# A change to a kernel

A Trainium2 kernel in Tile. Each change is traced through the code before it is run; then its result is given, and at the end why.

## The inputs

From the reference program:

~~~python
D_MODEL = 1024
BATCH = 1
SEQ = 256
DEPTH = 2
HEAD_DIM = 64
GDN_WIDTH = 3 * D_MODEL // 8
CONV_WIDTH = D_MODEL // 4
FOX_WIDTH = D_MODEL - GDN_WIDTH - CONV_WIDTH
MIX_WIDTH = GDN_WIDTH + CONV_WIDTH + FOX_WIDTH
GDN_HEADS = GDN_WIDTH // HEAD_DIM
FOX_HEADS = FOX_WIDTH // HEAD_DIM
GDN_SHORT_CONV = 4
GDN_CHUNK = 64
CONV_KERNEL = 31
FOX_BLOCK = 128
FFN_DENSE = ((8 * D_MODEL // 3 + 127) // 128) * 128
N_EXPERTS = 8
TOP_K = 2
FFN_EXPERT = 7 * D_MODEL // 2
MOE_BLOCK = 128
N_DENSE = (DEPTH + 1) // 2
N_MOE = DEPTH // 2
DEEPNORM_ALPHA = (2 * DEPTH) ** 0.25
DEEPNORM_BETA = (8 * DEPTH) ** -0.25
LN_EPS = 1e-5
NORM_EPS = 1e-6
IN_SIZES = (GDN_WIDTH, GDN_WIDTH, GDN_WIDTH, GDN_HEADS, GDN_HEADS, GDN_WIDTH,
            2 * CONV_WIDTH,
            FOX_WIDTH, FOX_WIDTH, FOX_WIDTH, FOX_HEADS)
IN_COLS = sum(IN_SIZES)
DEPTH_2 = 1
CHUNK = 64
Q_BLOCK = 128
A_HEADS = 8
A_HEAD_DIM = 64
A_WIDTH = A_HEADS * A_HEAD_DIM
IDX_HEADS = 4
IDX_DIM = 64
TOPK_MAX = 256
def setup_inputs(seed=0):
    out = dict(first_inputs(seed))
    for name, value in second_inputs(seed + 1).items():
        if name != "x":
            out[name + "_2"] = value
    return out
def setup_inputs(seed=0):
    import zlib
    import numpy as np
    out = dict(_drawn_inputs(seed))
    spreads = {}
    factors = {'gdn_norm_w': 3.026,
     'cnv_dw_b': 3.656,
     'cnv_ln_g': 3.473,
     'cnv_ln_b': 7.7,
     'ffn1_norm_2': 4.639,
     'mix_norm_2': 3.427,
     'a_q_gain_2': 8.0,
     'a_k_gain_2': 8.0,
     'ssm_lambda_re_2': 64.0,
     'ssm_lambda_im_2': 27.8,
     'ssm_log_dt_2': 30.232,
     'ssm_b_re_2': 39.816,
     'ssm_b_im_2': 40.448,
     'ssm_c_re_2': 40.36,
     'ssm_c_im_2': 39.4,
     'mem_norm_2': 8.0,
     'm_q_gain_2': 8.0,
     'm_k_gain_2': 8.0,
     'ffn2_norm_2': 7.118,
     'final_norm_2': 7.762,
     'rel_bias_2': 4.414}
    for name, (base, spread) in spreads.items():
        noise = np.random.default_rng([zlib.crc32(name.encode()), seed]).standard_normal(out[name].shape)
        drawn = base * np.exp(spread * noise) if base else spread * noise
        out[name] = jnp.asarray(drawn.astype(out[name].dtype))
    for name, factor in factors.items():
        out[name] = (out[name] * factor).astype(out[name].dtype)
    return out
~~~

## The kernel

This version passes the check below. Parts that the changes do not touch are left out, as marked.

~~~python
import math
from contextlib import ExitStack, contextmanager
import numpy as np
import concourse.bass as bass
import concourse.tile as tile
from concourse import mybir
F32 = mybir.dt.float32
F32R = mybir.dt.float32r
BF16 = mybir.dt.bfloat16
I32 = mybir.dt.int32
U32 = mybir.dt.uint32
AF = mybir.ActivationFunctionType
ALU = mybir.AluOpType
AX = mybir.AxisListType
LOGEXP, SILU, SIGMOID = "natural_log_exp_and_others", "silu_and_others", "sigmoid_and_others"
P = 128
D = 1024
KC = D // P
T = 256
# ... lines 20 to 30 left out
    same = (r // 64) == (c // 64)
# ... lines 32 to 70 left out
PCOLS2 = [("f1n", 8), ("mxn", 8), ("f2n", 8), ("men", 8), ("aqg", 1), ("akg", 1), ("mqg", 1), ("mkg", 1),
          ("sd", 2), ("lre", 8), ("lim", 8), ("ldt", 8), ("bre", 128), ("bim", 128), ("cre", 128), ("cim", 128)]
def offsets(cols):
    o, d = 0, {}
    for n, w in cols:
# ... lines 76 to 80 left out
class Net:
    def __init__(self, ctx, tc, A, dbg=None):
        self.tc, self.nc, self.A, self.ctx = tc, tc.nc, A, ctx
        self.dbg = dbg or {}
        nc = self.nc
        E = ctx.enter_context
        self.cp = E(tc.tile_pool(name="consts", bufs=1))
        self.raw = E(tc.tile_pool(name="raw", bufs=4))
        self.wp = E(tc.tile_pool(name="wp", bufs=3))
        self.ap = E(tc.tile_pool(name="act", bufs=1))
        self.dp = E(tc.tile_pool(name="dram", bufs=1, space=bass.MemoryType.DRAM))
# ... lines 92 to 103 left out
        self.bias_t, self.places = {}, [(self.raw, "raw")] * 4
        self.table(LOGEXP)
# ... lines 106 to 116 left out
    def bias(self, v):
        if v not in self.bias_t:
            t = self.cp.tile([P, 1], F32, name=f"bias{len(self.bias_t)}")
            self.nc.vector.memset(t, v)
            self.bias_t[v] = t
        return self.bias_t[v]
    def col1(self, n):
        o, w = OFF1[n]
        return self.p1[:, o:o + w]
    def col2(self, n):
        o, w = OFF2[n]
        return self.p2[:, o:o + w]
# ... lines 129 to 149 stand in the diff
        mm(out, lh, rl, start=False, stop=False, skip_group_check=True)
        mm(out, ll, rh, start=False, stop=stop, skip_group_check=True)
    @contextmanager
    def banks(self, **tags):
        with self.tc.tile_pool(name="ps", bufs=1, space=bass.MemoryType.PSUM) as pool:
            self.pp, self.tags = pool, tags
            yield
    def ps(self, tag, name):
        return self.pp.tile([P, 512], F32, name=f"{tag}_{name}", tag=tag, bufs=self.tags[tag])
    @staticmethod
    def weave(*gens):
        gens = [iter(g) for g in gens]
        while gens:
            for g in list(gens):
                try:
                    next(g)
                except StopIteration:
                    gens.remove(g)
# ... lines 168 to 176 stand in the diff
            wl = wl.rearrange("p (k c) -> p k c", k=8)
# ... lines 178 to 188 stand in the diff
            for t in range(2):
                for k in range(n):
                    s = slice(t * P, t * P + P)
                    self.mm3(ps[:, t, :cols], xh[:, k0 + k, s], xl[:, k0 + k, s], wh[:, k, :], wl[:, k, :],
                             k0 + k == 0 and t == 0, k0 + k == nk - 1)
            k0 += n
        return ps
    def proj_s(self, tag, src, xT, cols, sb):
        xh, xl = xT
        (wh, wl), = self.weights(src, 8 * cols)
        wh, wl = (w.rearrange("p (k c) -> p k c", c=cols) for w in (wh, wl))
        ps = self.ps("a", "pS")
        for k in range(8):
            self.mm3(ps[:cols, :T], wh[:, k, :], wl[:, k, :], xh[:, k, :], xl[:, k, :], k == 0, k == 7)
        self.nc.scalar.activation(sb, ps[:cols, :T], AF.Copy)
        ps = self.ps(tag, "pSt").rearrange("p (t n) -> p t n", t=2)
        for t in range(2):
            self.nc.tensor.transpose(ps[:, t, :cols], sb[:, t * P:t * P + P], self.ident[:cols, :cols])
        return ps[:, :, :cols]
    def split_t(self, tag, x, hl, kcs, gains=None, src0=0):
# ... lines 209 to 212 left out
        for b in range(0, len(kcs), step):
# ... lines 214 to 219 left out
            if gains is None:
                k0, n = sub[0], len(sub)
                src = ps[:, :n].rearrange("p k t n -> p k (t n)")
                nc.scalar.activation(hi[:, k0:k0 + n, :], src, AF.Copy)
                nc.vector.tensor_tensor(lo[:, k0:k0 + n, :], src, hi[:, k0:k0 + n, :].bitcast(F32), op=ALU.subtract)
            else:
                for i, kc in enumerate(sub):
                    src = ps[:, i].rearrange("p t n -> p (t n)")
                    g = gains[:, kc:kc + 1]
                    nc.scalar.activation(hi[:, kc, :], src, AF.Copy, scale=g)
                    nc.vector.scalar_tensor_tensor(lo[:, kc, :], src, g, hi[:, kc, :].bitcast(F32),
                                                   op0=ALU.mult, op1=ALU.subtract)
    def new_xT(self):
        return (self.ap.tile([P, 8, T], F32R, name="xTh"), self.ap.tile([P, 8, T], F32R, name="xTl"))
    def load_rows(self, t, name, r0, n):
        src = self.A[name]
        self.nc.gpsimd.dma_start(t[:, :n, :], bass.AP(tensor=src.tensor, offset=src.offset + r0 * D,
# ... lines 237 to 242 left out
    def sigmoid(self, t, src):
        S = self.nc.scalar
        S.activation(t, src, AF.Exp, scale=-1.0)
        S.activation(t, t, AF.Ln, bias=self.bias(1.0))
        return S.activation(t, t, AF.Exp, scale=-1.0)
    def table(self, name, after=None):
        if after is None:
            self.nc.scalar.preload_act_table_set(name)
        else:
            with self.tc.issue_after(after.ins):
                self.nc.scalar.preload_act_table_set(name)
    def ffn(self, fp, s1, s3, s2, xT, evac, spare=iter(())):
        nc = self.nc
        nj = F1 // 256
        acc = [self.ps("acc", f"acc{i}") for i in range(4)]
        def up(j):
            p1 = self.proj_a(s1(j), xT)
            p3 = self.proj_a(s3(j), xT)
            s = fp.tile([P, 2, T], F32, name="ffs", bufs=2)
            self.last = nc.scalar.activation(s, p1, AF.Silu)
# ... lines 263 to 265 left out
            nc.scalar.activation(hh, s, AF.Copy)
            nc.vector.tensor_tensor(hl, s, hh.bitcast(F32), op=ALU.subtract)
            return hh, hl
        def down(j, hh, hl):
            for k, (wh, wl) in enumerate(self.weights(s2(j))):
                for t in range(2):
                    for h in range(2):
                        ts, hs = slice(t * P, t * P + P), slice(h * 512, h * 512 + 512)
                        self.mm3(acc[2 * t + h], hh[:, k, ts], hl[:, k, ts], wh[:, hs], wl[:, hs],
# ... lines 275 to 285 left out
        self.table(LOGEXP, self.last)
        down(nj - 1, *prev)
        for t in range(2):
            for h in range(2):
                evac(t, h, acc[2 * t + h])
    def mixer1(self, l, x, xT):
        nc, A, ident = self.nc, self.A, self.ident
        V, S, PE = nc.vector, nc.scalar, nc.tensor
        wA, wB, wS = A["w_in_a"], A["w_in_b"], A["w_in_s"]
        mp = self.mp
        half = (slice(0, 64), slice(64, 128))
        def mm(out, lhsT, rhs, start=True, stop=True, **kw):
            PE.matmul(out, lhsT, rhs, start=bool(start), stop=bool(stop), skip_group_check=True, **kw)
# ... lines 299 to 303 left out
        ps = self.proj_s("g", wS[l], xT, 18, mp.tile([18, T], F32, name="projs", tag="rowf"))
# ... lines 305 to 308 left out
        S.activation(ay, ay, AF.Exp, scale=-1.0)
# ... lines 310 to 322 left out
        ps = self.ps("g", "cum").rearrange("p (t n) -> p t n", t=2)
# ... lines 324 to 335 left out
        ps = self.ps("g", "rows")
        for t in range(2):
            PE.transpose(ps[:18, t * P:t * P + P], cum[:, t, 0:18], ident)
        S.activation(rowf, ps[:18, :T], AF.Copy)
        S.activation(rows[:, 0, :], ps[:18, :T], AF.Copy)
        V.tensor_tensor(rows[:, 1, :], rowf, rows[:, 0, :].bitcast(F32), op=ALU.subtract)
# ... lines 342 to 346 left out
        V.tensor_tensor(kdc, gl, gc, op=ALU.subtract)
# ... lines 348 to 350 left out
        def conv4(out, ps, ct):
            w = cw[:, ct * 4:ct * 4 + 4]
            S.activation(out, ps, AF.Copy, scale=w[:, 3:4])
# ... lines 354 to 357 left out
        def pair_in(p):
            psj = self.proj_a(wA[l, p], xT)
# ... lines 360 to 365 left out
        E = {}
# ... lines 367 to 382 left out
        def pair_front(p):
            kq = kqs[p]
            sg = mp.tile([P, 2, T], F32, name="sg", bufs=3)
            S.activation(sg, kq, AF.Square)
# ... lines 387 to 412 left out
            for i in range(2):
# ... lines 414 to 418 left out
                S.activation(lb[:, 4 * p + 2 * i:4 * p + 2 * i + 2].rearrange("p i r c -> p (i r c)"), pl, AF.Copy)
# ... lines 420 to 431 left out
        def invert32(p):
# ... lines 433 to 454 left out
            for q in (0, 64):
# ... lines 456 to 458 left out
                S.activation(x5[hi], px[hi], AF.Copy)
            yield
            pu = self.ps("g", "u64")[:, :P].rearrange("p (i n) -> p i n", i=4)
            for q in (0, 64):
# ... lines 463 to 465 left out
                S.activation(tu[lo, :, 32:64], pu[lo], AF.Copy)
            yield
        def token_k(p):
# ... lines 469 to 472 left out
            pv = ps[:, :T].rearrange("p (t h d) -> p t h d", t=2, h=2)
            for dst, co in ((kbg[p], bege), (kd[p], kdc)):
                V.tensor_tensor(dst.rearrange("p t (h d) -> p t h d", h=2), pv,
# ... lines 476 to 495 left out
        def solve(p):
# ... lines 497 to 507 left out
            S.activation(ut[:, :, p * P:p * P + P], pu[:, :T].rearrange("p (t n) -> p t n", t=2), AF.Copy)
            for c in range(2):
                S.activation(wT[:, p, :].rearrange("p (t n) -> p t n", t=2)[:, :, half[c]],
                             pw[c][:, :P].rearrange("p (t n) -> p t n", t=2), AF.Copy)
# ... lines 512 to 517 left out
        def spare(c):
            names = TILES_A[2 * c:2 * c + 2]
            ps = self.proj_a(wA[l, c][:, :1024 * len(names)], xT, tiles=len(names))
            for i, n in enumerate(names):
                if n[0] == "v":
                    value(ps[:, i, :], int(n[1]))
                else:
                    S.activation({"b": glu[:, 0:2], "a": glu[:, 2:4], "f": foxqk[:, 0:3], "g": foxqk[:, 3:6]}[n[0]][:, int(n[1]), :],
                                 ps[:, i, :], AF.Copy)
# ... lines 527 to 537 left out
        def fox():
# ... lines 539 to 541 left out
            ps = self.proj_b(wB[l, 0], xT)
            S.activation(fv[:, :, 0:256], ps, AF.Copy)
            yield
            ps = self.proj_b(wB[l, 1], xT)
            S.activation(fv[:, :, 256:384], ps[:, :, 0:128], AF.Copy)
            S.activation(gate[:, :, 0:128], ps[:, :, 128:256], AF.Copy)
            yield
            for t in range(2):
# ... lines 550 to 552 left out
                pr = mp.tile([P, 6, T], F32, name="fp")
                for hs in ((0, 2), (1, 3), (4,), (5,)):
# ... lines 555 to 565 left out
                    V.tensor_tensor(sx[:, 3, hv], cc[:, t, hv], sx[:, 3, hv], op=ALU.subtract)
# ... lines 567 to 572 left out
                for h0 in (0, 2, 4):
# ... lines 574 to 578 left out
                    S.activation(pT[h0][:, :, :t + 1, :], pt[:, :, :t + 1, :], AF.Copy)
# ... lines 580 to 597 left out
        def scan():
# ... lines 599 to 603 left out
            for j in range(4):
# ... lines 605 to 607 left out
                if j:
                    pv = self.ps("g", "ws")
                    for p in range(3):
                        mm(pv[r, p * P:p * P + P], wT[:, p, cs], st[:, p, :])
                    V.tensor_tensor(ut[r, t, :], ut[r, t, :], pv[r, :384], op=ALU.subtract)
# ... lines 613 to 633 left out
                S.activation(o_sb[r, t, :], po[r, :384], AF.Copy)
                yield
        cv, csq = mp.tile([P, 2, T], F32, name="ccv"), glu[:, 0:2, :]
        def conv():
# ... lines 638 to 659 left out
            S.activation(csq, cv, AF.Square)
# ... lines 661 to 673 left out
        def gates():
            gsg = late[3]
            ps = self.proj_b(wB[l, 2], xT)
            S.activation(gate[:, :, 128:384], ps, AF.Copy)
# ... lines 678 to 684 left out
        mT = self.new_xT()
        for c in range(2):
            g = msc[:, 3 + c:4 + c]
            S.activation(mT[0][:, 3 + c, :], cv[:, c, :], AF.Copy, scale=g)
            V.scalar_tensor_tensor(mT[1][:, 3 + c, :], cv[:, c, :], g, mT[0][:, 3 + c, :].bitcast(F32),
                                   op0=ALU.mult, op1=ALU.subtract)
        self.split_t("f", mixed, mT, range(5, 8), gains=msc, src0=3)
        for t in range(2):
            sq = late[3][:, t, :]
            S.activation(sq, o_sb[:, t, :], AF.Square)
            rs = mp.tile([P, 6], F32, name="ors", bufs=2)
            V.tensor_reduce(rs, sq.rearrange("p (h d) -> p h d", h=6), axis=AX.X, op=ALU.add)
            self.rsqrt(rs, rs, 1.0 / 64, 1e-6)
            V.tensor_tensor(sq.rearrange("p (h d) -> p h d", h=6), gate[:, t, :].rearrange("p (h d) -> p h d", h=6),
                            rs[:, :, None].to_broadcast([P, 6, 64]), op=ALU.mult)
            V.tensor_tensor(mixed[:, t, 0:384], sq, o_sb[:, t, :], op=ALU.mult)
        self.dump(f"mixed{l}", mixed)
        self.dump(f"cv{l}", cv)
        self.split_t("g", mixed, mT, range(0, 3), gains=msc, src0=0)
        r, st = x, self.new_stats()
        for c in range(4):
            ps = self.proj_b(A["w_out"][l, c], mT)
# ... lines 707 to 713 left out
    def layer_norm_T(self, tag, r, st, rows, n=4, silu=False):
        nc = self.nc
        mv, rs = self.ap.tile([P, 2, 2], F32, name="bnmv"), self.ap.tile([P, 2], F32, name="bnrs")
        for t in range(2):
            nc.vector.bn_aggr(out=mv[:, t, :], in_=st[:, t, :n, :])
        last = self.rsqrt(rs, mv[:, :, 1], 1.0, 1e-5)
        if silu:
            self.table(SILU, last)
        xT = self.new_xT()
        for h in range(2):
            s = slice(h * 512, h * 512 + 512)
            for t in range(2):
                nc.vector.scalar_tensor_tensor(r[:, t, s], r[:, t, s], mv[:, t, 0:1], rows[:, 0, s], op0=ALU.subtract, op1=ALU.mult)
# ... lines 727 to 729 left out
    def layer_norm_x(self, r, st, rows):
        nc = self.nc
        mv, rs = self.ap.tile([P, 2, 2], F32, name="bnmv"), self.ap.tile([P, 2], F32, name="bnrs")
        self.table(LOGEXP, nc.scalar.activation(rs, st[:, :, 0, 0], AF.Copy))
        for t in range(2):
            nc.vector.bn_aggr(out=mv[:, t, :], in_=st[:, t, :2, :])
        self.rsqrt(rs, mv[:, :, 1], 1.0, 1e-5)
        for t in range(2):
            nc.vector.scalar_tensor_tensor(r[:, t, :], r[:, t, :], mv[:, t, 0:1], rows[:, 0, :], op0=ALU.subtract, op1=ALU.mult)
# ... lines 739 to 741 left out
        xT = self.new_xT()
# ... lines 743 to 745 left out
        A, nc = self.A, self.nc
# ... lines 747 to 753 left out
    def moe(self, fp, x, xT):
        nc, A, ident = self.nc, self.A, self.ident
        V, S, PE = nc.vector, nc.scalar, nc.tensor
        ps = self.proj_s("t", A["router"], xT, NE, fp.tile([NE, T], F32, name="projs"))
# ... lines 758 to 769 left out
        ps = self.ps("t", "pos").rearrange("p (t n) -> p t n", t=2)
# ... lines 771 to 778 left out
        for t in range(2):
            S.activation(xh[:, t, :], x[:, t, :], AF.Copy)
            V.tensor_tensor(xl[:, t, :], x[:, t, :], xh[:, t, :].bitcast(F32), op=ALU.subtract)
# ... lines 782 to 785 left out
        def gather(e, g):
            g += [fp.tile([P, 8, 2 * P], F32R, name=f"xe{c}{e // 2 % 2}") for c in "hl"]
            for k in range(8):
                pg = self.ps("t", "gat").rearrange("p (a n) -> p a n", a=2)
                for a, src in enumerate((xh, xl)):
                    for t in range(2):
                        PE.matmul(pg[:, a, :], src[:, t, k * P:k * P + P], oh[:, t, e:e + 2, :],
                                  start=t == 0, stop=t == 1, skip_group_check=True)
                S.activation(g[0][:, k, :], pg[:, 0, :], AF.Copy)
                self.last = V.tensor_copy(g[1][:, k, :], pg[:, 1, :])
                yield
        def up(e, b, xe):
            o = slice((e % 2) * P, (e % 2) * P + P)
            pp = []
            for nm in ("moe_w1", "moe_w3"):
                ps = self.ps("a", "up")
                k0 = 0
                for c in range(2):
                    for wh, wl in self.weights(A[nm][e, b, c]):
                        for k in range(2):
                            s = slice(k * 512, k * 512 + 512)
                            self.mm3(ps, xe[0][:, k0, o], xe[1][:, k0, o], wh[:, s], wl[:, s], k0 == 0, k0 == 7)
                            k0 += 1
                pp.append(ps)
            s = fp.tile([P, 512], F32, name="mos", bufs=2)
            self.last = S.activation(s, pp[0], AF.Silu)
            V.tensor_tensor(s, s, pp[1], op=ALU.mult)
            return s
        def down(e, b, s, py):
# ... lines 815 to 819 left out
            S.activation(hh, ptv, AF.Copy)
            V.tensor_tensor(hl, ptv, hh.bitcast(F32), op=ALU.subtract)
            k = 0
            for c in range(2):
                for wh, wl in self.weights(A["moe_w2"][e, 2 * b + c]):
                    for h in range(2):
                        hs = slice(h * 512, h * 512 + 512)
                        self.mm3(py[h], hh[:, k, :], hl[:, k, :], wh[:, hs], wl[:, hs], b == 0 and k == 0, b == 6 and k == 3)
                    k += 1
        def combine(e, py):
            yh, yl = fp.tile([P, 2, D], F32R, name="y").rearrange("p a n -> a p n")
            for h in range(2):
                hs = slice(h * 512, h * 512 + 512)
                S.activation(yh[:, hs], py[h], AF.Copy)
                V.tensor_tensor(yl[:, hs], py[h], yh[:, hs].bitcast(F32), op=ALU.subtract)
            for t in range(2):
                for h in range(2):
# ... lines 837 to 840 left out
                    V.scalar_tensor_tensor(acc[:, t, hs], pc, gt[:, t, e:e + 1], acc[:, t, hs], op0=ALU.mult, op1=ALU.add)
        def places(e):
# ... lines 843 to 848 left out
            S.activation(ohT, pt, AF.Copy)
# ... lines 850 to 855 left out
        V.tensor_tensor(g[:, 0], m8[:, :, 1], m8[:, :, 0], op=ALU.subtract)
        self.table(SILU, S.activation(g[:, 1], g[:, 0], AF.Exp))
# ... lines 858 to 863 left out
        acc = x
        with self.tc.issue_after(self.last.ins):
            V.tensor_scalar(acc, x, ALPHA, None, op0=ALU.mult)
        steps, nxt = iter(()), []
        for e in range(NE):
            py = None
            for b in range(7):
                if (e, b) == (0, 1) or (e > 1 and e % 2 == 0 and b == 0):
                    more = [(fp, f"early{i}") for i in range(3)] + [(fp, "rows"), (self.ap, "xTh"), (self.ap, "xTl")] if not e else []
                    self.places = more + self.places + spares[1 - e // 2 % 2]
                if e % 2 and e + 1 < NE and b == 4:
                    self.places = [p for p in self.places if p not in spares[1 - e // 2 % 2]]
# ... lines 876 to 879 left out
                if prev is not None:
                    down(*prev)
                    if prev[1] == 6:
                        combine(prev[0], prev[3])
                next(steps, None)
                if e % 2 == 0 and b == 6:
                    ohT = places(e)
                if b == 0:
                    py = [self.ps("y", "y0"), self.ps("y", "y1")]
                prev = (e, b, s, py)
            if e % 2 and e + 1 < NE:
                for _ in steps:
# ... lines 892 to 899 stand in the diff
        mxf, mxi = fp.tile([P, 1], F32, name="mxf"), fp.tile([P, 1], I32, name="mxi")
        V.tensor_reduce(mxf, pc[:, :NE], axis=AX.X, op=ALU.max)
        V.tensor_copy(mxi, mxf)
        most = nc.values_load(mxi[0:1, 0:1], min_val=0, max_val=T)
        with self.tc.If(most > P):
            ecur = fp.tile([P, 1], F32, name="ecur")
            V.memset(ecur, 0.0)
            with self.tc.For_i(0, NE, 1) as e:
                one = fp.tile([P, 2, NE], F32, name="one")
                V.tensor_scalar(one[:, 0, :], iota[:, :NE], ecur, None, op0=ALU.is_equal)
                V.tensor_scalar(ecur, ecur, 1.0, None, op0=ALU.add)
                pe, ge = fp.tile([P, 2], F32, name="pe"), fp.tile([P, 2], F32, name="ge")
                for dst, src in ((pe, pos), (ge, gt)):
                    for t in range(2):
                        V.tensor_tensor(one[:, 1, :], one[:, 0, :], src[:, t, :], op=ALU.mult)
# ... lines 915 to 926 left out
                for k in range(8):
                    pg = self.ps("t", "g2")
                    for i in range(4):
                        src = (xh, xl)[i // 2].bitcast(F32)
                        PE.matmul(pg[:, :P], src[:, i % 2, k * P:k * P + P], o2[:, i % 2, :], start=i == 0, stop=i == 3)
                    V.tensor_copy(x2[:, k, :], pg[:, :P])
                y2 = fp.tile([P, D], F32, name="y2", tag="y")
                for b in range(7):
                    pp = []
                    for nm in ("moe_w1", "moe_w3"):
                        ps = self.ps("a", "up2")
                        for c in range(2):
                            w = self.raw.tile([P, 2048], F32, name="raw")
# ... lines 940 to 942 left out
                        pp.append(ps)
                    s2 = fp.tile([P, 512], F32, name="mos", bufs=2)
# ... lines 945 to 951 left out
                    for c in range(2):
                        w = self.raw.tile([P, 2048], F32, name="raw")
                        nc.sync.dma_start(w, A["moe_w2"][bass.ds(e, 1), 2 * b + c].rearrange("o p n -> (o p) n"))
                        for h in range(2):
                            py = self.ps("a", "y2")
                            hs = slice(h * 512, h * 512 + 512)
                            for k in range(2):
                                PE.matmul(py, h2[:, 2 * c + k, :], w[:, k * 1024 + h * 512:k * 1024 + h * 512 + 512], start=k == 0, stop=k == 1)
                            if b + c == 0:
                                V.tensor_scalar(y2[:, hs], py, g2, None, op0=ALU.mult)
                            else:
                                V.scalar_tensor_tensor(y2[:, hs], py, g2, y2[:, hs], op0=ALU.mult, op1=ALU.add)
                for t in range(2):
                    for h in range(2):
                        hs = slice(h * 512, h * 512 + 512)
# ... lines 967 to 973 stand in the diff
        xn = tp.tile([P, 2, D], F32, name="rmsx")
        for t in range(2):
            nc.scalar.activation(xn[:, t, :], x[:, t, :], AF.Square, accum_out=ss[:, t:t + 1])
        last = self.rsqrt(ss, ss, 1.0 / D, 1e-6)
        if silu:
            self.table(SILU, last)
        for t in range(2):
            nc.vector.tensor_scalar(xn[:, t, :], x[:, t, :], ss[:, t:t + 1], None, op0=ALU.mult)
        xT = self.new_xT()
        self.split_t(tag, xn, xT, range(8), gains=gains)
        return xT
    def ffn2(self, fp, i, x, final=None):
        A, nc = self.A, self.nc
        xT = self.rms_T("a", fp, x, self.col2(f"f{i}n"), silu=True)
        r = x
        def evac(t, h, ps):
            s = slice(h * 512, h * 512 + 512)
            nc.vector.scalar_tensor_tensor(r[:, t, s], ps, 0.5, x[:, t, s], op0=ALU.mult, op1=ALU.add)
# ... lines 992 to 1005 stand in the diff
        nc.vector.scalar_tensor_tensor(out, pv, gain, sq[:, :w], op0=ALU.mult, op1=ALU.mult)
    def discretize(self):
        nc, A = self.nc, self.A
        V, S = nc.vector, nc.scalar
        self.p2 = self.cp.tile([P, N2], F32, name="p2")
        nc.gpsimd.dma_start(self.p2, A["pcol2"])
        c2 = self.col2
        self.mag = self.cp.tile([P, 8], F32, name="mag")
        def sm(name):
            return self.cp.tile([P, 8], F32, name=name)
        lr, li = c2("lre"), c2("lim")
        dt, th, k, r, sn, cs, t1, t2 = (sm(f"s5_{i}") for i in range(8))
        S.activation(dt, c2("ldt"), AF.Exp)
# ... lines 1019 to 1033 left out
        self.table(LOGEXP, S.activation(cs, t1, AF.Sin))
        am, ai, den, fr, fi = (sm(f"s5_{i}") for i in range(8, 13))
        V.tensor_tensor(am, self.mag, cs, op=ALU.mult)
        V.tensor_scalar(am, am, -1.0, None, op0=ALU.add)
        V.tensor_tensor(ai, self.mag, sn, op=ALU.mult)
        V.tensor_tensor(t1, lr, lr, op=ALU.mult)
        V.tensor_tensor(t2, li, li, op=ALU.mult)
        V.tensor_tensor(den, t1, t2, op=ALU.add)
        V.reciprocal(den, den)
        V.tensor_tensor(t1, am, lr, op=ALU.mult)
        V.tensor_tensor(t2, ai, li, op=ALU.mult)
        V.tensor_tensor(fr, t1, t2, op=ALU.add)
        V.tensor_tensor(fr, fr, den, op=ALU.mult)
        V.tensor_tensor(t1, ai, lr, op=ALU.mult)
        V.tensor_tensor(t2, am, li, op=ALU.mult)
        V.tensor_tensor(fi, t1, t2, op=ALU.subtract)
# ... lines 1050 to 1061 stand in the diff
        kept = self.keep(tp)
        c2 = self.col2
        cs, sn, fr, fi = self.s5
        mem, xn = tp.tile([P, 2, D], F32, name="mem"), tp.tile([P, D], F32, name="memsq")
        nc.gpsimd.dma_start(mem, A["mem"])
        ss = tp.tile([P, 2], F32, name="memss")
        for t in range(2):
            last = S.activation(xn, mem[:, t, :], AF.Square, accum_out=ss[:, t:t + 1])
        self.table(LOGEXP, last)
        self.rsqrt(ss, ss, 1.0 / D, 1e-6)
        for t in range(2):
            V.tensor_scalar(mem[:, t, :], mem[:, t, :], ss[:, t:t + 1], None, op0=ALU.mult)
        yield
        mT = tuple(tp.tile([P, 8, T], F32R, name=f"memT{i}") for i in range(2))
# ... lines 1076 to 1086 stand in the diff
        nc.gpsimd.dma_start(bk, A["buckets"])
        ps = self.ps("a", "bv")
        PE.matmul(ps[:8, :], rb, bk, start=True, stop=True)
        bv = tp.tile([8, 512], F32, name="bv")
        V.tensor_copy(bv, ps[:8, :])
        self.biasd = self.dp.tile([8, T * 513], F32, name="biasd")
        for t in range(2):
            d = P * (1 - t)
            nc.gpsimd.dma_start(bass.AP(tensor=self.biasd.tensor, offset=self.biasd.offset + t * P * 513 + d, ap=[[T * 513, 8], [513, P], [1, 383]]),
                                bv[:, None, d:d + 383].to_broadcast([8, P, 383]))
        yield
        bre, bim = (c2(n).rearrange("p (s c) -> p s c", c=16) for n in ("bre", "bim"))
        frb, fib = (f[:, :, None].to_broadcast([P, 8, 16]) for f in (fr, fi))
        bb = tp.tile([P, 2, 8, 2, 16], F32, name="bb")
        V.memset(bb, 0.0)
        V.memset(self.cT, 0.0)
        t3, t4 = tp.tile([P, 8, 16], F32, name="t3s"), tp.tile([P, 8, 16], F32, name="t4s")
        for i, (p, q, op) in enumerate(((bre, bim, ALU.subtract), (bim, bre, ALU.add))):
# ... lines 1105 to 1109 left out
        for i in range(2):
            for hf in range(2):
                ps = self.ps("a", "bbT")
                PE.transpose(ps[:, :P], bb[:, i, 4 * hf:4 * hf + 4].rearrange("p s g c -> p (s g c)"), ident)
                V.tensor_copy(self.bbT[:, i, hf, :], ps[:, :P])
            yield
        cre, cim = (c2(n).rearrange("p (s c) -> p s c", c=16) for n in ("cre", "cim"))
        for g in range(2):
            pr = slice(g * 64, g * 64 + 64)
            V.tensor_copy(self.cT[pr, 0, :, g * 16:g * 16 + 16], cre[pr])
            V.tensor_scalar(self.cT[pr, 1, :, g * 16:g * 16 + 16], cim[pr], -1.0, None, op0=ALU.mult)
        tb = tp.tile([P, 2, 8, T], F32, name="tb")
# ... lines 1122 to 1126 left out
        e1, e2 = tp.tile([P, 8, P], F32, name="e1"), tp.tile([P, 8, P], F32, name="e2")
        n = 2
        while n < T:
            h = n // 2
            ch, sh = ct[:, :, h:h + 1], stb[:, :, h:h + 1]
            cn, sn_ = ct[:, :, n:n + 1], stb[:, :, n:n + 1]
            V.tensor_tensor(e1[:, :, 0:1], ch, ch, op=ALU.mult)
            V.tensor_tensor(e2[:, :, 0:1], sh, sh, op=ALU.mult)
            V.tensor_tensor(cn, e1[:, :, 0:1], e2[:, :, 0:1], op=ALU.subtract)
            V.scalar_tensor_tensor(sn_, ch, 2.0, sh, op0=ALU.mult, op1=ALU.mult)
            m = n - 1
            cb, sb = cn.to_broadcast([P, 8, m]), sn_.to_broadcast([P, 8, m])
            for dst, p, q, op in ((ct, cb, sb, ALU.subtract), (stb, sb, cb, ALU.add)):
                V.tensor_tensor(e1[:, :, :m], ct[:, :, 1:n], p, op=ALU.mult)
                V.tensor_tensor(e2[:, :, :m], stb[:, :, 1:n], q, op=ALU.mult)
                V.tensor_tensor(dst[:, :, n + 1:2 * n], e1[:, :, :m], e2[:, :, :m], op=op)
            n *= 2
# ... lines 1144 to 1156 stand in the diff
        def mm(out, lhsT, rhs, start=True, stop=True, **kw):
            PE.matmul(out, lhsT, rhs, start=bool(start), stop=bool(stop), skip_group_check=True, **kw)
        ki, qi = mp.tile([P, T], F32, name="ki"), mp.tile([P, 2, T], F32, name="qi")
        ka, qa = mp.tile([P, T], F32, name="ka"), mp.tile([P, 4, T], F32, name="qa")
        qm, us = mp.tile([P, 2, T], F32, name="qm"), mp.tile([P, 2, T], F32, name="us")
        drop = mp.tile([P, 2, T], F32, name="drop")
        nc.gpsimd.dma_start(drop, A["limit"])
        dropb = mp.tile([P, 2, T], BF16, name="dropb")
        ps = self.proj_a(wA[2], xT)
        S.activation(us, ps, AF.Copy)
        ps = self.proj_a(wA[0], xT)
        S.activation(ki, ps[:, 0, :], AF.Copy)
        self.norm_heads(mp, ps[:, 1:2, :], 1, c2("akg"), ka)
        ps = self.proj_a(wA[1], xT)
        S.activation(qi, ps, AF.Copy)
        ps = self.proj_s("g", A["w2_in_s"], xT, 68, mp.tile([68, T], F32, name="projs"))
# ... lines 1173 to 1175 left out
        def queries():
            for c in range(2):
                ps = self.proj_a(wA[3 + c], xT)
                self.norm_heads(mp, ps, 2, c2("aqg"), qa[:, 2 * c:2 * c + 2, :].rearrange("p c t -> p (c t)"))
            ps = self.proj_a(wA[5], xT)
            self.norm_heads(mp, ps, 2, c2("mqg"), qm.rearrange("p c t -> p (c t)"))
# ... lines 1182 to 1203 left out
        def states():
            for hf in range(2):
                py = self.ps("f", "ssy")
                for s1 in (0, 2):
# ... lines 1208 to 1211 left out
                    for s0 in range(2):
                        r = slice((s1 + s0) * 32, (s1 + s0) * 32 + 32)
                        pp = self.ps("f", "bu").rearrange("p (i n) -> p i n", i=2)
                        for i in range(2):
                            mm(pp[:, i, :], self.bbT[r, i, hf, :], us[r, hf, :])
# ... lines 1217 to 1220 left out
                    V.tensor_tensor(z[:, 1], b[1][:, 0], b[0][:, 1], op=ALU.subtract)
# ... lines 1222 to 1229 left out
                    V.tensor_tensor(z[:, 0], b[0][:, 0], b[1][:, 1], op=ALU.subtract)
                    V.tensor_tensor(z[:, 1], b[1][:, 0], b[0][:, 1], op=ALU.add)
                    for s0 in range(2):
                        k = (s1 + s0) * 32
                        for i in range(2):
                            mm(py[k:k + 32, :T], self.cT[:, i, 4 * hf + s1 + s0, :], z[:, i, s0, :], start=i == 0, stop=i == 1,
                               tile_position=(0, k))
                    yield
                V.scalar_tensor_tensor(ys[:, hf, :], us[:, hf, :], c2("sd")[:, hf:hf + 1], py[:, :T], op0=ALU.mult, op1=ALU.add)
                yield
        def gelu():
            u = mp.tile([P, 2, 2, T], F32, name="bu0")[:, 0]
            S.activation(u, ys, AF.Square)
# ... lines 1243 to 1247 left out
            self.last = S.activation(u, u, AF.Exp, scale=-1.0)
            V.tensor_tensor(ys, ys, u, op=ALU.mult)
            return split(("qi", "drop"), ys, 2)
        def split(tags, src, n):
            hl = tuple(mp.tile([P, n, T], F32R, name=f"{t}s", tag=t) for t in tags)
            S.activation(hl[0], src, AF.Copy)
            V.tensor_tensor(hl[1], src, hl[0].bitcast(F32), op=ALU.subtract)
            return hl
        def softmax(out, lgt, nh, scale):
            sx = mp.tile([P, 3, 8], F32, name="sx", bufs=2)
            for dst, src in lgt():
                V.tensor_reduce(sx[:, 0, dst], src, axis=AX.X, op=ALU.max)
# ... lines 1260 to 1263 left out
            for h in range(nh):
                last = S.activation(out[:, h, :], out[:, h, :], AF.Copy, scale=sx[:, 2, h:h + 1])
            return last
        om = mp.tile([P, 2, T], F32, name="om")
        def memory(t):
# ... lines 1269 to 1271 left out
            for h in range(4):
                r = half[h % 2]
                mm(pp[h % 2][:, (h // 2) * T:(h // 2) * T + T], qm[r, h // 2, ts], self.mkT[r, h // 2, :])
            yield
            pv = [q.rearrange("p (h n) -> p h n", h=2) for q in pp]
            self.last3 = softmax(lgt, lambda h=None: [(slice(o, 4, 2), pv[o]) for o in range(2)] if h is None else pv[h % 2][:, h // 2, :], 4, 0.125)
            yield
            po = self.ps("g", "mo")
            for o in range(2):
# ... lines 1281 to 1285 left out
                S.activation(pT, pt.rearrange("p (i n) -> p i n", i=4), AF.Copy)
                for i in range(2):
                    h = 2 * i + o
                    for m in range(2):
                        mm(po[half[o], i * P:i * P + P], self.mv[:, m, h * 64:h * 64 + 64], pT[:, 2 * i + m, :], start=m == 0, stop=m == 1)
# ... lines 1291 to 1293 left out
        def attend(t):
# ... lines 1295 to 1312 left out
            for m in range(t + 1):
                for h in range(0, 8, 4):
# ... lines 1315 to 1317 left out
                    S.activation(pT[:, m, h:h + 4, :], pt, AF.Copy)
# ... lines 1319 to 1323 left out
            pv = po.rearrange("p (c n) -> p c n", c=4)
            self.last2 = S.activation(oT[0][:, :, ts], pv, AF.Copy)
            V.tensor_tensor(oT[1][:, :, ts], pv, oT[0][:, :, ts].bitcast(F32), op=ALU.subtract)
            yield
        G = [mp.tile([P, 2, D], F32, name=f"gate{b}") for b in range(3)]
        def gates():
            for b in (2, 1, 0):
                for c in range(4):
                    ps = self.proj_b(A["w2_in_g"][4 * b + c], xT)
                    S.activation(G[b][:, :, c * 256:c * 256 + 256], ps, AF.Copy)
# ... lines 1334 to 1341 left out
        done = [i.ins for i in (self.last, self.last2, self.last3)]
# ... lines 1343 to 1350 left out
        def opened(b):
            with after(*done):
                for h in range(2):
                    s = slice(h * 512, h * 512 + 512)
                    self.last = S.activation(G[b][:, :, s], G[b][:, :, s], AF.Sigmoid)
            done[:] = [self.last.ins]
        def branch(lhs, src, evac):
            parts = self.weights(src)
            for t in range(2):
                for h in range(2):
                    ts, hs = slice(t * P, t * P + P), slice(h * 512, h * 512 + 512)
                    acc = self.ps("f", "br")
                    for k, (wh, wl) in enumerate(parts):
                        self.mm3(acc, lhs[0][:, k, ts], lhs[1][:, k, ts], wh[:, hs], wl[:, hs], k == 0, k == 1)
                    evac(t, hs, acc)
        def glu_b(t, hs, ps):
            sb = mp.tile([P, 512], F32, name="nhsq", bufs=2)
            with after(*done):
                self.last = S.activation(sb, ps, AF.Sigmoid)
# ... lines 1370 to 1374 left out
        done[:] = [self.last.ins]
        opened(0)
        self.table(LOGEXP, self.last)
# ... lines 1378 to 1381 left out
        mT = None
        for h in range(2):
            hs = slice(h * 512, h * 512 + 512)
            acc = [self.ps("g", "br") for _ in range(2)]
            for i, (wh, wl) in enumerate(self.weights(A["w_o_a"][h])):
                for t in range(2):
                    ts = slice(t * P, t * P + P)
                    for k in range(2):
                        ws = slice(k * 512, k * 512 + 512)
                        self.mm3(acc[t], oT[0][:, 2 * i + k, ts], oT[1][:, 2 * i + k, ts], wh[:, ws], wl[:, ws],
                                 i + k == 0, i + k == 2)
            for t in range(2):
                V.tensor_tensor(G[0][:, t, hs], G[0][:, t, hs], acc[t], op=ALU.mult)
                V.tensor_tensor(G[0][:, t, hs], G[0][:, t, hs], G[2][:, t, hs], op=ALU.add)
            mT = mT or self.new_xT()
            self.split_t("g", G[0], mT, range(4 * h, 4 * h + 4), src0=4 * h)
        r = x
        for c in range(4):
            ps = self.proj_b(A["w2_out"][c], mT)
# ... lines 1401 to 1403 left out
    def finish(self, tp, x, out):
        nc = self.nc
        rows = tp.tile([P, 2, D], F32, name="rows")
        self.load_rows(rows, "fin", 0, 1)
        ss = tp.tile([P, 2], F32, name="rmss", bufs=2)
        y = tp.tile([P, 2, D], F32, name="rmsx")
        for t in range(2):
            nc.scalar.activation(y[:, t, :], x[:, t, :], AF.Square, accum_out=ss[:, t:t + 1])
# ... lines 1412 to 1419 left out
def pack_b(w, cols=256):
    s, n, c = w.shape[:-2], len(w.shape) - 2, w.shape[-1]
    k = w.shape[-2] // P
    w = w.reshape(s + (k, P, c // cols, cols))
    w = w.transpose(tuple(range(n)) + (n + 2, n + 1, n, n + 3))
    return np.ascontiguousarray(w).reshape(s + (c // cols, P, k * cols))
# ... lines 1426 to 1438 left out
def pack_first(I):
# ... lines 1440 to 1446 left out
    cols = {}
    for l in range(2):
# ... lines 1449 to 1451 left out
        cols[f"rowp{l}"] = np.broadcast_to(rowp, (P, 24))
        cols[f"cw{l}"] = cw.reshape(4, 9, P).transpose(2, 1, 0).reshape(P, 36)
        cols[f"mix{l}"] = chan(I["mix_scale"][l], 8)
        cols[f"gnw{l}"] = np.concatenate([I["gdn_norm_w"][l]] * 2)[:, None]
        cols[f"dww{l}"] = I["cnv_dw_w"][l].reshape(31, 2, P).transpose(2, 1, 0).reshape(P, 62)
        cols[f"dwb{l}"] = chan(I["cnv_dw_b"][l], 2)
        cols[f"clg{l}"] = chan(I["cnv_ln_g"][l], 2)
        cols[f"clb{l}"] = chan(I["cnv_ln_b"][l], 2)
    out["pcol1"] = np.ascontiguousarray(np.concatenate([cols[n] for n, _ in PCOLS1], 1))
# ... lines 1461 to 1474 left out
def pack_second(I):
# ... lines 1476 to 1480 left out
    out["mem"] = np.ascontiguousarray(I["mem_2"][0].reshape(2, P, D).transpose(1, 0, 2))
    out["mem_k"] = pack_a(I["w_mem_kv_2"][0][:, :256])[0]
    out["mem_v"] = pack_b(I["w_mem_kv_2"][0][:, 256:])[0]
# ... lines 1484 to 1491 left out
    cols = {"f1n": chan(I["ffn1_norm_2"][0], 8), "f2n": chan(I["ffn2_norm_2"][0], 8),
            "mxn": chan(I["mix_norm_2"][0], 8), "men": chan(I["mem_norm_2"][0], 8), "sd": chan(I["ssm_d_2"][0], 2)}
    for n, m in (("aqg", "a_q_gain_2"), ("akg", "a_k_gain_2"), ("mqg", "m_q_gain_2"), ("mkg", "m_k_gain_2")):
        cols[n] = np.concatenate([I[m][0]] * 2)[:, None]
    cols["lre"], cols["lim"] = (chan(I[n][0].reshape(-1), 8) for n in ("ssm_lambda_re_2", "ssm_lambda_im_2"))
    cols["ldt"] = chan(np.repeat(I["ssm_log_dt_2"][0], 64), 8)
    for n, m in (("bre", "ssm_b_re_2"), ("bim", "ssm_b_im_2")):
        cols[n] = I[m][0].reshape(8, P, 16).transpose(1, 0, 2).reshape(P, 128)
    for n, m in (("cre", "ssm_c_re_2"), ("cim", "ssm_c_im_2")):
        cols[n] = I[m][0].transpose(0, 2, 1).reshape(8, P, 16).transpose(1, 0, 2).reshape(P, 128)
    out["pcol2"] = np.ascontiguousarray(np.concatenate([cols[n] for n, _ in PCOLS2], 1))
    return out
def build(tc, A, out):
    with ExitStack() as ctx:
        net = Net(ctx, tc, A)
        nc = tc.nc
        def pool(name):
            return tc.tile_pool(name=name, bufs=1)
        x = net.ap.tile([P, 2, D], F32, name="x")
        nc.sync.dma_start(x, A["x"])
        net.discretize()
        with net.banks(a=2, g=4, f=2), pool("mix0") as net.mp:
            r, st = net.mixer1(0, x, net.to_T("g", x))
        with net.banks(a=4, acc=4), pool("ffn0") as fp:
            rows = net.load_rows(fp.tile([P, 2, D], F32, name="rows"), "ln_mix", 0, 2)
            xT = net.layer_norm_T("a", r, st, rows, silu=True)
            r, st = net.residual_ffn1(fp, 0, r, xT, net.prepare2(fp))
        with net.banks(a=2, g=4, f=2), pool("mix1") as net.mp:
            rows = net.load_rows(net.mp.tile([P, 2, D], F32, name="rows", tag="lb"), "ln_ffn", 0, 2)
            xT = net.layer_norm_T("g", r, st, rows, 2)
            r, st = net.mixer1(1, r, xT)
# ... lines 1523 to 1535 stand in the diff
            x = net.mixer2(x)
        with net.banks(a=4, acc=4), pool("ffn2") as fp:
            x = net.ffn2(fp, 2, x)
            net.finish(fp, x, out)
def kernel(**inputs):
    import concourse.bacc as _bacc
    from concourse.bass_utils import run_bass_kernel_spmd as _run
    I = {k: np.asarray(v) for k, v in inputs.items()}
    arrays = {**pack_first(I), **pack_second(I)}
    arrays["x"] = np.ascontiguousarray(I["x"][0].reshape(2, P, D).transpose(1, 0, 2))
    nc = _bacc.Bacc("TRN2", target_bir_lowering=False, num_devices=1)
    feeds, A = {}, {}
    for name, a in arrays.items():
        a = np.ascontiguousarray(a)
        feeds[f"in_{name}_dram"] = a
        A[name] = nc.dram_tensor(f"in_{name}_dram", a.shape, mybir.dt.from_np(a.dtype), kind="ExternalInput").ap()
# ... lines 1552 to 1556 left out
~~~

## The check

Each version is built for the chip and then run in the instruction-level simulator with its race detector on. The run must end, and the outputs must be finite and agree with the reference within bounds. A version can fail by a data race, a semaphore race, a deadlock, NaN or inf, wrong values, a read of memory that it has not written, or a refusal by the build. The simulator fills memory that was never written with NaN and refuses most reads of bytes that still belong to an earlier tile. Tile gives a tile its slot at its first write; tiles of one tag take their slots in the order in which the code first writes them, while other ready work may be reordered; a deadlock over slots is found when the kernel is built.

## Change 1, to the kernel above

~~~diff
--- before.py
+++ after.py
@@ -129,21 +129,22 @@
     def dump(self, name, ap):
         if name in self.dbg:
             self.nc.gpsimd.dma_start(self.dbg[name], ap)
-    def weights(self, src, n=2048):
-        nc = self.nc
+    def load(self, src, n=2048):
         pool, tag = self.places.pop(0)
         self.places.append((pool, tag))
         raw = pool.tile([P, 2048], F32, name="raw", tag=tag, bufs=4 if tag == "raw" else 1)
-        nc.sync.dma_start(raw[:, :n], src)
-        parts = []
-        for o in range(0, n, 1024):
-            m = min(1024, n - o)
-            wh = self.wp.tile([P, 1024], F32R, name="wh")
-            nc.scalar.activation(wh[:, :m], raw[:, o:o + m], AF.Copy)
-            wl = self.wp.tile([P, 1024], F32R, name="wl")
-            nc.vector.tensor_tensor(wl[:, :m], raw[:, o:o + m], wh[:, :m].bitcast(F32), op=ALU.subtract)
-            parts.append((wh[:, :m], wl[:, :m]))
-        return parts
+        self.nc.sync.dma_start(raw[:, :n], src)
+        return raw
+    def part(self, raw, o=0, m=1024):
+        nc = self.nc
+        wh = self.wp.tile([P, 1024], F32R, name="wh")
+        nc.scalar.activation(wh[:, :m], raw[:, o:o + m], AF.Copy)
+        wl = self.wp.tile([P, 1024], F32R, name="wl")
+        nc.vector.tensor_tensor(wl[:, :m], raw[:, o:o + m], wh[:, :m].bitcast(F32), op=ALU.subtract)
+        return wh[:, :m], wl[:, :m]
+    def weights(self, src, n=2048):
+        raw = self.load(src, n)
+        return [self.part(raw, o, min(1024, n - o)) for o in range(0, n, 1024)]
     def mm3(self, out, lh, ll, rh, rl, start, stop):
         mm = self.nc.tensor.matmul
         mm(out, lh, rh, start=start, stop=False, skip_group_check=True)
@@ -168,9 +169,9 @@
     def emit(self, *gens):
         for g in gens:
             self.weave(g)
-    def proj_a(self, src, xT, tiles=2):
+    def proj_a(self, src, xT, tiles=2, parts=None):
         xh, xl = xT
-        parts = self.weights(src, 1024 * tiles)
+        parts = parts or self.weights(src, 1024 * tiles)
         ps = self.ps("a", "pA").rearrange("p (t n) -> p t n", t=2)
         for t, (wh, wl) in enumerate(parts):
             wh = wh.rearrange("p (k c) -> p k c", k=8)
@@ -178,11 +179,11 @@
             for k in range(8):
                 self.mm3(ps[:, t, :], wh[:, k, :], wl[:, k, :], xh[:, k, :], xl[:, k, :], k == 0, k == 7)
         return ps
-    def proj_b(self, src, xT, cols=256, nk=8):
+    def proj_b(self, src, xT, cols=256, nk=8, parts=None):
         xh, xl = xT
         ps = self.ps("a", "pB").rearrange("p (t n) -> p t n", t=2)
         k0 = 0
-        for wh, wl in self.weights(src, nk * cols):
+        for wh, wl in parts or self.weights(src, nk * cols):
             wh = wh.rearrange("p (k c) -> p k c", c=cols)
             wl = wl.rearrange("p (k c) -> p k c", c=cols)
             n = wh.shape[1]
@@ -892,8 +893,9 @@
                     pass
                 xe = nxt
         down(*prev)
+        self.places = [(self.raw, "raw")] * 4
+        mem = self.memory_load(fp, ("early0", "early1"))
         combine(prev[0], prev[3])
-        self.places = [(self.raw, "raw")] * 4
         pc = self.ps("t", "cnt")
         for t in range(2):
             PE.matmul(pc[:, :NE], self.ones, sel[:, t, :], start=t == 0, stop=t == 1)
@@ -967,7 +969,7 @@
                         py = self.ps("a", "y2")
                         PE.matmul(py, oT2[:, t, :], y2[:, hs], start=True, stop=True)
                         V.tensor_tensor(acc[:, t, hs], acc[:, t, hs], py, op=ALU.add)
-        return acc
+        return acc, mem
     def rms_T(self, tag, tp, x, gains, silu=False):
         nc = self.nc
         ss = tp.tile([P, 2], F32, name="rmss", bufs=2)
@@ -992,14 +994,12 @@
         w, o = A[f"ffn{i}_in"], A[f"ffn{i}_out"]
         self.ffn(fp, lambda j: w[j], lambda j: w[11 + j], lambda j: o[j], xT, evac)
         return r
-    def norm_heads(self, tp, ps, n, gain, out, tag="g"):
+    def norm_heads(self, tp, ps, n, gain, out, tag="g", sq="nhsq"):
         nc = self.nc
         w = n * T
         pv = ps.rearrange("p c t -> p (c t)")
-        sq = tp.tile([P, 512], F32, name="nhsq", bufs=2)
-        last = nc.scalar.activation(sq[:, :w], pv, AF.Square)
-        if tag == "a":
-            self.table(LOGEXP, last)
+        sq = tp.tile([P, 512], F32, name=sq, bufs=2)
+        nc.scalar.activation(sq[:, :w], pv, AF.Square)
         p2 = self.ps(tag, "nh")
         nc.tensor.matmul(p2[:, :w], self.C["one64"], sq[:, :w], start=True, stop=True)
         self.rsqrt(sq[:, :w], p2[:, :w], 1.0 / 64, 1e-6)
@@ -1050,12 +1050,28 @@
         V.tensor_tensor(fi, fi, den, op=ALU.mult)
         self.s5 = cs, sn, fr, fi
     def keep(self, tp):
-        t = tp.tile([P, 2048], F32, name="kept")
-        bbT, cT, mkT, mv = (t[:, i * 512:i * 512 + 512] for i in range(4))
-        self.bbT = bbT.rearrange("p (i h n) -> p i h n", i=2, h=2)
-        self.cT = cT.rearrange("p (i s c) -> p i s c", i=2, s=8)
-        self.mkT, self.mv = mkT.rearrange("p (c t) -> p c t", c=2), mv.rearrange("p (t n) -> p t n", t=2)
+        t = tp.tile([P, 1024], F32, name="kept")
+        self.bbT = t[:, :512].rearrange("p (i h n) -> p i h n", i=2, h=2)
+        self.cT = t[:, 512:].rearrange("p (i s c) -> p i s c", i=2, s=8)
         return t
+    def keep_mem(self, tp, **kw):
+        t = tp.tile([P, 1024], F32, name="keptm", **kw)
+        self.mkT, self.mv = t[:, :512].rearrange("p (c t) -> p c t", c=2), t[:, 512:].rearrange("p (t n) -> p t n", t=2)
+        return t
+    def memory_load(self, fp, tags):
+        mT = [fp.tile([P, 8, T], F32R, name="memT", tag=t) for t in tags]
+        for i in range(2):
+            self.nc.gpsimd.dma_start(mT[i], self.memd[i])
+        raw = [self.load(self.A[n]) for n in ("mem_k", "mem_v")]
+        return mT, raw, [self.part(raw[0]), self.part(raw[0], 1024), self.part(raw[1])]
+    def memory_keys(self, fp, mT, raw, parts):
+        kept = self.keep_mem(fp, tag="y")
+        ps = self.proj_a(None, mT, parts=parts[:2])
+        self.norm_heads(fp, ps, 2, self.col2("mkg"), self.mkT.rearrange("p c t -> p (c t)"), "t", "mos")
+        ps = self.proj_b(None, mT, parts=[parts[2], self.part(raw[1], 1024)])
+        self.nc.scalar.activation(self.mv, ps, AF.Copy)
+        self.memk = self.dp.tile([P, 1024], F32, name="memk")
+        self.nc.gpsimd.dma_start(self.memk, kept)
     def prepare2(self, tp):
         nc, A, ident = self.nc, self.A, self.ident
         V, S, PE = nc.vector, nc.scalar, nc.tensor
@@ -1076,11 +1092,9 @@
         for k in range(0, 8, 2):
             self.split_t("a", mem, mT, range(k, k + 2), gains=c2("men"), src0=k)
             yield
-        ps = self.proj_a(A["mem_k"], mT)
-        self.norm_heads(tp, ps, 2, c2("mkg"), self.mkT.rearrange("p c t -> p (c t)"), "a")
-        yield
-        ps = self.proj_b(A["mem_v"], mT)
-        S.activation(self.mv, ps, AF.Copy)
+        self.memd = [self.dp.tile([P, 8, T], F32R, name=f"memd{i}") for i in range(2)]
+        for i in range(2):
+            nc.gpsimd.dma_start(self.memd[i], mT[i])
         yield
         rb, bk = tp.tile([32, 8], F32, name="rb"), tp.tile([32, 512], F32, name="bk")
         nc.gpsimd.dma_start(rb, A["rel_bias"])
@@ -1144,13 +1158,14 @@
             yield
         self.rot = self.dp.tile([P, 2, 8, T], F32, name="rot")
         nc.gpsimd.dma_start(self.rot, tb)
-        self.kept = self.dp.tile([P, 2048], F32, name="kept")
+        self.kept = self.dp.tile([P, 1024], F32, name="kept")
         nc.gpsimd.dma_start(self.kept, kept)
     def mixer2(self, x):
         nc, A, ident = self.nc, self.A, self.ident
         V, S, PE = nc.vector, nc.scalar, nc.tensor
         mp, c2 = self.mp, self.col2
         nc.gpsimd.dma_start(self.keep(mp), self.kept)
+        nc.gpsimd.dma_start(self.keep_mem(mp), self.memk)
         xT = self.rms_T("g", mp, x, c2("mxn"))
         wA = A["w2_in_a"]
         half = (slice(0, 64), slice(64, 128))
@@ -1523,13 +1538,14 @@
         with net.banks(a=4, y=2, t=2), pool("moe") as fp:
             rows = net.load_rows(fp.tile([P, 2, D], F32, name="rows"), "ln_mix", 2, 2)
             xT = net.layer_norm_T("t", r, st, rows)
-            r = net.moe(fp, r, xT)
+            r, mem = net.moe(fp, r, xT)
             rows = net.load_rows(fp.tile([P, 2, D], F32, name="rows"), "ln_ffn", 2, 2)
             st = net.new_stats()
             for t in range(2):
                 for h in range(2):
                     nc.vector.bn_stats(out=st[:, t, h, :], in_=r[:, t, h * 512:h * 512 + 512])
             x = net.layer_norm_x(r, st, rows)
+            net.memory_keys(fp, *mem)
         with net.banks(a=4, acc=4), pool("ffn1") as fp:
             x = net.ffn2(fp, 1, x)
         with net.banks(a=2, g=4, f=2), pool("mix2") as net.mp:
~~~

### Trace

1. Hunks in order.
   - `weights` splits into `load` (tag "raw" or a `places` entry, sync DMA) and `part` (tags "wh"/"wl", `wp` bufs=3).
   - `proj_a`/`proj_b` take `parts`.
   - `moe` resets `places` earlier, calls `memory_load` before `combine`, and returns `acc, mem`.
   - `norm_heads` gets an `sq` name and loses its `table(LOGEXP, last)`.
   - `keep` shrinks to 1024 columns; `keep_mem`, `memory_load` and `memory_keys` are new.
   - `prepare2` stores mT to `memd` instead of projecting; DRAM `kept` becomes [P,1024].
   - `mixer2` loads `memk`.
   - `build` calls `memory_keys` after `layer_norm_x`, inside the moe pools and banks.

2. `load` and `part`. For n=2048 the comprehension gives o=0 and 1024, m=1024 each. For `proj_s` with cols=18, n=144: o=0, m=144, and the slice returned is `wh[:, :144]`, as before. All DMAs still go out on sync. One difference: both halves read the same raw tile through separate calls; its release depends on both, as before. Nothing is lost.

3. `parts or self.weights(...)`. A nonempty list of tuples is truthy and `None` is falsy. `src=None` is used only with parts given, so `weights(None)` is never reached. In `proj_a` two parts give t=0,1; in `proj_b` each part of 1024 columns at cols=256 gives n=4, so k0 goes 0, 4, 8 and the stop flag falls on k=7. Shapes agree with the old calls on `mem_k` and `mem_v`.

4. Is `places` reset too early? `down(*prev)` issues its weights before the reset. `combine` prints only `fp.tile(... name="y")`, activations and vector ops, plus lines 837 to 840 left out. The two `load` calls then take `(self.raw, "raw")`, so they do not land in "early0".

5. `memT` in tags "early0"/"early1". The earlier occupants are raw tiles [P,2048] F32, 8192 bytes per partition; `memT` is [P,8,256] F32R, 8*256*4 = 8192 bytes. The slot does not grow. Its first write is the gpsimd DMA, which waits for release of the last raw tile there; that release follows its ACT and DVE splits, all issued before. Does a later tile in the moe pool ask for "early0" before `memory_keys` reads memT? The printed fallback tiles are "ecur", "one", "pe", "ge", "mos" and "y"; lines 915 to 926 and 945 to 951 are left out, and the tags there cannot be settled from print.

6. Who writes `memd` before it is read? In `prepare2` the four `split_t` calls with k=0,2,4,6 fill all 8 chunks of both mT tiles; then `nc.gpsimd.dma_start(self.memd[i], mT[i])`. The DRAM tiles have separate names memd0 and memd1, whole-tile store and whole-tile load, in pool `dp`, which lives for the entire kernel. Tile records the write-then-read, so the load waits for the store's completion. Queue order alone would not do that: the Trainium skill's DMA page says two DMAs on one queue are unordered without a semaphore wait.

7. Is F32R legal in these DMAs? The same DMA page says a float32r source is read as float32 and so a float32r destination always casts, and that casting needs a DMA from GpSimd. Both directions are `nc.gpsimd`. The values were already rounded by ACT and DVE writes to F32R, so the cast has nothing left to change, and matmul operands remain typed F32R.

8. `wp` with bufs=3. `memory_load` takes three wh and three wl: mem_k low, mem_k high, mem_v low. All three are held until `memory_keys`. Does anything between allocate wh? `combine`, the count matmul, `values_load`, the printed fallback (`self.raw.tile` with F32 matmuls directly from `w`), bn_stats and printed `layer_norm_x` do not. In `memory_keys`, `proj_a` consumes parts 0 and 1; the fourth, `self.part(raw[1], 1024)`, is created after `proj_a`'s matmuls in code. Its slot is freed by those matmuls, which need only memT, parts 0 and 1 and a bank of "a". No arrow returns from the fourth part to them, so there is no cycle.

9. Raw slots across the `If`. mem_k's tile is released after parts 0 and 1; mem_v's is held until `part(raw[1], 1024)`. The fallback allocates raw tiles per b: 2 for w1, 2 for w3, 2 for w2, so 6, and 42 over seven b. With one of four slots held, three remain. Could the fourth fallback tile be forced onto mem_v's slot? Slots come from a free pool, and each `w` is consumed by its own matmuls before further tiles are needed; three suffice.

10. PSUM in `memory_keys`. The open banks are a=4, y=2, t=2, eight in all. pA takes "a", "nh" takes "t", pB takes "a". `one64` matmul writes nh; `rsqrt` reads it; the final `scalar_tensor_tensor` reads pv from PSUM and sq from SBUF, one PSUM tensor input. The "mos" scratch is [P,512] F32 with bufs=2, same shape as in `up`.

11. "y" tag for `keptm`. [P,1024] F32 is 4096 bytes against the 8192 of y. First write is the key output, after combine's last read of y and, in the fallback, y2's. mkT covers columns 0 to 511 (512 elements), mv covers 512 to 1023 as [P,2,256] matching pB. So the DMA to `memk` reads only written bytes.

12. Removed `table(LOGEXP, last)`. `rsqrt` now runs in the moe phase after `layer_norm_x`, which itself asks for LOGEXP. If the scheduler moves it beyond a SILU preload of `ffn2`, is the result garbage? The ScalarE page says a pass puts a load before every activation that needs one; the preloads affect time.

13. `kept` and `mixer2`. `keep` is 512 for bbT plus 512 for cT; bbT gets 2*2*128 by copies, cT is memset and then filled, so the store is full. DRAM [P,1024] matches both ends. In mixer2 `keep` and `keep_mem` take 4096 bytes each, equal to the old 8192, and `keep_mem(mp)` resets `self.mkT` and `self.mv` to the new tile before `memory(t)` reads them. In ffn0 the tile shrinks. `prepare2` no longer uses mkT or mv in printed lines.

14. `moe` has one return, unpacked in `build` as `r, mem`; `mem` is `(mT, raw, parts)`, matching `memory_keys(fp, *mem)`. The call lies inside the pool and banks contexts of moe, so "early0", "mos", "y" and the banks are alive. `self.pp` still names that pool.

15. Weighing: no printed line gives a certain fault. The riskiest new accesses are the long-held tiles (three wp pairs, mem_v's raw, memT) across the conditional block; the wp case closes with `proj_a` standing before `self.part(raw[1], 1024)`, and the raw case with three free slots. The residue is a hidden tag in the fallback and acceptance of F32R DRAM tiles. The forecast is that the version passes.

Verdict before the run: it passes the check (chance of passing: 82 in 100).

### Result

The version deadlocked.

~~~text
DeadlockException: Deadlock detected!
Tile wh_15777 (needed by I-15778, InstActivation from kernel.py::141) is waiting for a slot of tag 'wh' (without tag= or offset=, a tile's tag is its name) of pool 'wp' (bufs=3); all of that tag's slots are held by wh_15151, wh_15155, wh_15159.
Tile raw_15298 (needed by I-15205, BassTileConditionalBlock from kernel.py::906) is waiting for a slot of tag 'raw' (without tag= or offset=, a tile's tag is its name) of pool 'raw' (bufs=4); only 1 of that tag's slots is held (by raw_15149), but this control-flow block can't start until as many are free as its body uses.
If the tiles on a line above must be live at the same time, raise bufs= for their tag or give some of them another tag.
  line 1569, in kernel: with tile.TileContext(nc, schedule_with_timeline_sim=True) as tc:
~~~

## Trying a fix

The message shows two waits that close a ring. The block at line 906, `with self.tc.If(most > P)`, starts only when all the `raw` slots its body uses are free; with one of four held, that body must use four. `memory_load` loads `mem_v` whole before the block, but only `self.part(raw[1], 1024)` in `memory_keys`, after the block, finishes reading it; by that order raw_15149 is its tile. That fourth part is wh_15777, which waits for the slots of wh_15151, wh_15155 and wh_15159, freed by projections that also stand behind the block. Steps 8 and 9 missed this reservation. The fault is the whole-tile `mem_v` load. A repair must leave no `raw` tile held across the block as long as its body uses all four slots. Splitting that load keeps all three early parts and borrows no other tag, which left-out lines might use.

~~~diff
--- before.py
+++ after.py
@@ -1063,11 +1063,11 @@
         for i in range(2):
             self.nc.gpsimd.dma_start(mT[i], self.memd[i])
-        raw = [self.load(self.A[n]) for n in ("mem_k", "mem_v")]
-        return mT, raw, [self.part(raw[0]), self.part(raw[0], 1024), self.part(raw[1])]
-    def memory_keys(self, fp, mT, raw, parts):
+        parts = self.weights(self.A["mem_k"]) + self.weights(self.A["mem_v"][:, :1024], 1024)
+        return mT, parts
+    def memory_keys(self, fp, mT, parts):
         kept = self.keep_mem(fp, tag="y")
         ps = self.proj_a(None, mT, parts=parts[:2])
         self.norm_heads(fp, ps, 2, self.col2("mkg"), self.mkT.rearrange("p c t -> p (c t)"), "t", "mos")
-        ps = self.proj_b(None, mT, parts=[parts[2], self.part(raw[1], 1024)])
+        ps = self.proj_b(None, mT, parts=parts[2:] + self.weights(self.A["mem_v"][:, 1024:], 1024))
         self.nc.scalar.activation(self.mv, ps, AF.Copy)
         self.memk = self.dp.tile([P, 1024], F32, name="memk")
~~~

Both early `raw` tiles are now fully split before the block, so all four slots can come free. The second half of `mem_v` is loaded after it, and its `wh` slot is freed by `proj_a`, which needs nothing from that half. The column slices give the same two parts in the same order. Remaining risks are left-out fallback lines that use `early0`, `early1` or `wh`, and the F32R round trip through DRAM. Passing is likely. Chance of passing: 83 in 100.

The patched version passed the check.

The run confirms that no deadlock remains; it does not test the two halves of the split load alone, and the patched version was not run on a chip. The patch cures the fault and gives up the early load of `mem_v`'s second half. The cause's "A repair must leave no `raw` tile held across the block" is shown only for the four `raw` slots of this version: the message also offers "raise bufs= for their tag", which no run here tried.

## Why change 1 failed

The deciding rule is Tile's: a `tc.If` is scheduled as one unit and starts only when as many slots are free as its body uses for tiles not already held. `proj_a` stands behind it because both take banks of tag "a", first written in code order. Before the change `prepare2` loaded and projected `mem_k` and `mem_v` long before the block, so neither held a slot across it.

On a chip. The build stops while the instructions are being ordered, so no program exists and nothing reaches a chip.

The trace in hindsight. Step 9 went wrong. It asked whether mem_v's raw tile could starve the block and closed with "three suffice", treating the body's tiles as if they were allocated one by one from the pool. Its count of 6 raw tiles per b and 42 over seven is right but beside the point: what counts is how many slots must be free before the block begins.

Step 8 was also false. "No arrow returns from the fourth part" looked only at what the matmuls of `proj_a` read. It named the bank of "a" that they need but omitted that the block uses that tag earlier, through `self.ps("a", "up2")`. Step 15 repeated both closings. The patched version still holds the `wh` slots and both `memT` tiles across the block, and passes.

To carry over. When a change holds a tile across a Tile `If`, check whether the block's body uses other tiles of that tile's tag: the block starts only when as many slots are free as its body uses for them, so a holder released only by work ordered after the block closes a cycle if too few slots are left.
